# A change to a kernel

A Trainium2 kernel in raw Bass. Each change is traced through the code before it is run; then its result is given, and at the end why.

## The inputs

From the reference program:

~~~python
D_MODEL = 1024
BATCH = 1
SEQ = 256
DEPTH = 2
CHUNK = 64
HG_HEADS = 4
HG_DK = 128
HG_W = HG_HEADS * HG_DK
RET_HEADS = 4
RET_DK = 128
RET_DV = 256
RET_QK = RET_HEADS * RET_DK
RET_V = RET_HEADS * RET_DV
ML_HEADS = 4
ML_DK = 128
ML_DV = 256
ML_QK = ML_HEADS * ML_DK
ML_V = ML_HEADS * ML_DV
CONV_W = 4
D_FF = 4 * D_MODEL
EPS = 1e-6
GATE_CAP = 15.0
ROPE_BASE = 10000.0
N_EVEN = (DEPTH + 1) // 2
N_ODD = DEPTH // 2
EVEN_IN = 4 * HG_W + 2 * RET_QK + 2 * RET_V
EVEN_OUT = HG_W + RET_V
ODD_IN = 2 * ML_QK + 2 * ML_V + 2 * ML_HEADS
DEPTH_2 = 1
DN_HEADS = 4
DN_HEAD_DIM = 128
DN_WIDTH = DN_HEADS * DN_HEAD_DIM
DN_CONV = 4
DN_CHUNK = 64
MB_HEADS = 8
MB_HEAD_DIM = 64
MB_WIDTH = MB_HEADS * MB_HEAD_DIM
MB_BLOCK = 256
MB_TOPK = 3
MB_QCHUNK = 32
N_BRANCH = 2
IN_COLS = 4 * DN_WIDTH + 2 * DN_HEADS + 4 * MB_WIDTH + N_BRANCH * D_MODEL
NORM_EPS = 1e-6
_drawn_inputs = setup_inputs
def setup_inputs(seed=0):
    out = dict(first_inputs(seed))
    for name, value in second_inputs(seed + 1).items():
        if name != "x":
            out[name + "_2"] = value
    return out
def setup_inputs(seed=0):
    import zlib
    import numpy as np
    out = dict(_drawn_inputs(seed))
    spreads = {}
    factors = {'hg_lower_bound': 2.918,
     'od_conv_b': 7.428,
     'g_pre_2': 8.0,
     'g_post_2': 8.0,
     'a_log_2': 5.963,
     'dn_norm_g_2': 8.0}
    for name, (base, spread) in spreads.items():
        noise = np.random.default_rng([zlib.crc32(name.encode()), seed]).standard_normal(out[name].shape)
        drawn = base * np.exp(spread * noise) if base else spread * noise
        out[name] = jnp.asarray(drawn.astype(out[name].dtype))
    for name, factor in factors.items():
        out[name] = (out[name] * factor).astype(out[name].dtype)
    return out
~~~

## The kernel

This version passes the check below. Parts that the changes do not touch are left out, as marked.

~~~python
from contextlib import ExitStack
import numpy as np
import concourse.bass as bass
import concourse.mybir as mybir
from concourse.alu_op_type import AluOpType as ALU
F32 = mybir.dt.float32
F32R = mybir.dt.float32r
BF16 = mybir.dt.bfloat16
ACT = mybir.ActivationFunctionType
AX = mybir.AxisListType.X
P = 128
T = 256
TT = T // P
D = 1024
# ... lines 15 to 23 left out
def plan_tiles():
# ... lines 25 to 57 left out
    feature_major("bk", "w_in", 2056 + 512)
    token_major("bv", "w_in", 2056 + 1024)
    token_major("bz", "w_in", 2056 + 1536)
# ... lines 61 to 88 left out
def plan_lin():
# ... lines 90 to 101 left out
    g += ["n2a0", "n2a1", "dz", "*dk", "dq", "dv", "*drow", "*dbeta", "*dkt", "bq",
          "bk", "*dvt", "bv", "bz", "gd0", "*gate", "gd1", "*dyt", "*bt0", "*bt1", "*bt2",
# ... lines 104 to 107 left out
SPECIAL = {name[1:]: n for n, name in enumerate([g for g in _LIN if g[0] == "*"])}
def level_masks():
    s, t = np.arange(P)[:, None], np.arange(P)[None, :]
    masks = [s == t]
# ... lines 112 to 118 stand in the diff
    ident = np.eye(P, dtype=f)
    ones = np.ones((P, P), f)
    causal = np.concatenate([(s <= t), np.ones((P, P)), (s <= t)], 1).astype(f)
    below = np.where(t <= s, 0.0, NEG)
# ... lines 123 to 128 stand in the diff
    decay = [np.where(w >= 0, np.exp(np.log1p(-2.0 ** (-5 - h)) * np.maximum(w, 0)) * dk ** -0.5, 0.0) for h in range(H)]
    half = dk // 2
    freq = f(10000.0) ** (-np.arange(half, dtype=f) / f(half))
    ang = (np.arange(T, dtype=f)[None, :] * freq[:, None]).astype(f).astype(np.float64)
    cos, sin = np.cos(ang), np.sin(ang)
    even = {"decay": np.concatenate(decay, 1), "cos": np.concatenate([np.tile(cos, (2, 2))], 1),
            "sin": np.concatenate([np.tile(-sin, (1, 2)), np.tile(sin, (1, 2))], 0)}
    return table, {k: v.astype(f) for k, v in even.items()}
def offsets(table):
    at, out = 0, {}
# ... lines 139 to 153 left out
NCOL = _at
ROWS = ["n0post", "n0mpost", "n1post", "n1mpost", "bgate", "gpost"]
O_AT = dict(q=0, k=1024, v=2048, og=4096, w=6144, pt=7680, rows=9216, junk=13568, pre=15616, y=0)
S_AT = dict(k=0, q=1024, v=2048, bq=3072, qg=4096, vb=5120, D=6144, at=7168, X=8192, Y=9216, Pm=10240, am=11264,
# ... lines 158 to 163 stand in the diff
ARENA = 17920
E_AT = dict(qs=0, k=1024, b=2048, D=3072, Z0=4096, Z1=5120, scd=6144, sco=7168, vhg=7680, rq=8704, rk=9728,
            ghg=10752, rv=11776, gret=13824, swap_rq=13824, swap_rk=14848, even=15872, y=0, pt=3072, junk=4608)
LEAD = dict(xs=8192, bias=4096, z=11264, r=17664)
GATE = dict(z=0, src=16, mag=24, e=32, q=40, q2=48, sp=56, sum=64, ealog=72)
# ... lines 169 to 172 left out
def build(nc, weights, cols, rows, const, const_even, masks, x_in, out, stop=None):
    with ExitStack() as ctx:
        def sb(name, shape, dt=F32):
            return ctx.enter_context(nc.sbuf_tensor(name, shape, dt))
        def sem(name):
            return ctx.enter_context(nc.semaphore(name))
        raw_at = -(-nc.sbuf_base // 32) * 32
        raw = sb("raw", [P, RAW, TILE])
        w_lo = nc.alloc_sbuf_tensor_at("w_lo", [P, RAW, TILE], F32R, offset=raw_at)
        w_hi = sb("w_hi", [P, SPLIT, TILE], F32R)
        x = sb("x", [P, TT, D])
        h_both = sb("h_both", [P, 12, 2, T], F32R)
        h_hi, h_lo = h_both[:, :, 0, :], h_both[:, :, 1, :]
        f_hi = sb("f_hi", [P, 2, 4, T], F32R)
        f_lo = sb("f_lo", [P, 2, 4, T], F32R)
        rowbuf = sb("rowbuf", [P, D])
# ... lines 189 to 195 stand in the diff
        arena = sb("arena", [P, ARENA])
        lin = [ctx.enter_context(nc.psum_tensor(f"lin{i}", [P, 1024], F32)) for i in range(2)]
        acc = ctx.enter_context(nc.psum_tensor("acc", [P, 2048], F32))
# ... lines 199 to 202 left out
        def const_of(name, rows_=P):
            return cst[0:rows_, C_AT[name][0]:C_AT[name][1]]
        ident, ones = const_of("ident"), const_of("ones")
        def gate_part(part):
            return part[:, 0, :, :].rearrange("p c t -> p (c t)")
        whole_ones = f_hi[:, 1, 0, 0:P]
        def gate(name, n=8):
# ... lines 210 to 215 stand in the diff
        def low_block(name, i, b, off=0):
            a = S_AT[name] + off + 64 * i
            return arena[64 * b:64 * b + 64, a:a + 64]
        def own_blocks(ap, b, at=None):
            c = 64 * b if at is None else at
            return ap[64 * b:64 * b + 64, :].rearrange("p (n t) -> p n t", n=8)[:, :, c:c + 64]
        def by_tile(ap):
            return ap.rearrange("p (t h) -> p t h", t=TT)
        def ev(name, n=1024, off=0):
            return arena[:, E_AT[name] + off:E_AT[name] + off + n]
# ... lines 226 to 253 left out
        dve_step = sem("dve_step")
# ... lines 255 to 297 left out
        l2_done = sem("l2_done")
        erow_ready = sem("erow_ready")
        kbg_ready = sem("kbg_ready")
# ... lines 301 to 306 stand in the diff
        X_ready = sem("X_ready")
        Y_ready = sem("Y_ready")
        length_ready = sem("length_ready")
# ... lines 310 to 345 left out
            def after(s, n=1):
                seen[s.name] = seen.get(s.name, 0) + n
                eng.wait_ge(s, seen[s.name])
# ... lines 349 to 377 left out
        def _(sp):
# ... lines 379 to 382 left out
            for n in range(1, n_tiles):
# ... lines 384 to 387 left out
                elif n >= RAW:
# ... lines 389 to 399 left out
        def _(pool):
            pool.wait_ge(loaded[1], 16)
            pool.dma_start(msk[:, :], masks).then_inc(s_even, 16)
            pool.dma_start(arena[:, E_AT["even"]:E_AT["even"] + CE_W], const_even).then_inc(s_even, 16)
            for i in range({"even": 1, "mlp0": 2, "odd": 3, "mlp1": 4}.get(stop, 6)):
                if i == 5:
                    for o in range(1, 4):
                        pool.wait_ge(taps_ready, 1 + o)
                        at = S_AT["pre"] + (o - 1) * 1024
                        v, tap = (arena[:, a:a + 1024].rearrange("p (b t) -> p b t", b=4) for a in (S_AT["v"], at))
# ... lines 410 to 426 stand in the diff
                pool.dma_start(rowbuf[:, :], rows[i:i + 1, :].to_broadcast([P, D])).then_inc(s_row, 16)
        @block.tensor
        def _(pe):
# ... lines 430 to 479 left out
            def project_token_major(name, halves=(0, 1), token_tiles=(0, 1), between=None):
                if 0 in halves and 0 in token_tiles:
                    open_pair(name)
                for i in halves:
                    n = FIRST[name] + i
                    hi = high_tile(n)
                    for t in token_tiles:
                        o = pair(name)[:, t * 512:(t + 1) * 512]
                        for k in range(4):
                            w = slice(k * 512, (k + 1) * 512)
                            h = [part[:, t * P:(t + 1) * P] for part in chunk(4 * i + k)]
                            pe.matmul(o, h[0], hi[:, w], start=i == 0 and k == 0, stop=False)
                            pe.matmul(o, h[1], hi[:, w], start=False, stop=False)
                        if between and t == 0:
                            between()
                    lo = low_tile(n)
                    for t in token_tiles:
                        for k in range(4):
                            mm = pe.matmul(pair(name)[:, t * 512:(t + 1) * 512], chunk(4 * i + k)[0][:, t * P:(t + 1) * P],
                                           lo[:, k * 512:(k + 1) * 512], start=False, stop=i == 1 and k == 3)
                    if 1 in token_tiles:
                        mm.then_inc(tile_used, 1)
# ... lines 502 to 538 left out
            def transposes(names, src, first=0, to=None):
                for i, name in enumerate(names):
                    open_pair(name)
                    for c in range(4):
                        for t in range(TT):
                            at = c * T + t * P
                            mm = pe.transpose(pair(name)[:, at:at + P], src(first + 4 * i + c, t), ident)
                    mm.then_inc(lin_special, 1)
                late.extend(((first if to is None else to) + 4 * i, name) for i, name in enumerate(names))
            def turned(t, b, names, done, scaled=False):
# ... lines 549 to 554 left out
                for k in range(4 * b, 4 * b + 4):
                    at = LEAD["xs"] + t * D + k * P
                    src = arena[:, at:at + P] if scaled else x[:, t, k * P:(k + 1) * P]
# ... lines 558 to 721 left out
            def first_projection(name):
# ... lines 723 to 731 left out
                def low(ks):
                    for k in ks:
                        for b in range(2):
                            w = slice(k * 256 + b * P, k * 256 + (b + 1) * P)
                            mm = pe.matmul(pair(name)[:, b * T:(b + 1) * T], w_lo[:, 0, w], h_hi[:, k, :], start=False,
                                           stop=k == DC - 1 and b == 1)
                    return mm
# ... lines 739 to 747 left out
                low(range(4, 8)).then_inc(tile_used, 1)
# ... lines 749 to 857 left out
            def to_columns(which, base, first=0):
                for i, w in enumerate(which):
                    for t in range(TT):
                        at = first + (i * TT + t) * H
                        mm = pe.transpose(acc[:, at:at + H], row(w, base)[:, t * P:(t + 1) * P], ident[0:H, 0:H])
# ... lines 863 to 869 left out
            project_token_major("mv0", (0,), (0,))
            gate_sums()
            project_token_major("mv0", (0,), (1,))
            after(c_gate)
            turned_columns(GATE_ACC["row"], stat[:, 56:64]).then_inc(crow_done, 1)
            project_token_major("mv0", (1,))
            def maximum_columns():
                after(crow_ready)
                for t in range(TT):
                    at = GATE_ACC["m"] + t * H
                    mm = pe.transpose(acc[:, at:at + H], row(8)[:, t * P:(t + 1) * P], ident[0:H, 0:H])
                mm.then_inc(cols_done, 1)
            project_token_major("mv1", (0,), between=maximum_columns)
            after(cols_read)
            columns_as_rows("mrow", [96 + t * H + h for h in range(H) for t in range(TT)])
            project_token_major("mv1", (1,))
# ... lines 886 to 892 left out
            project_token_major("mo0")
# ... lines 894 to 907 left out
            project_token_major("mo1", (0,))
# ... lines 909 to 913 left out
            project_token_major("mo1", (1,), between=first_heads)
# ... lines 915 to 919 left out
            def at(name, n=P, off=0):
                return arena[:, S_AT[name] + off:S_AT[name] + off + n]
            def srow(i):
                return row(i, S_AT["rows"])
            def fill(name, half):
                (project_feature_major if name in ("dk", "dq", "dv", "bq", "bk") else project_token_major)(name, (half,))
            def sum_squares(src):
                after(l2_sq)
                for i in range(8):
                    for b in range(2):
                        mm = pe.matmul(acc[64 * b:64 * b + 64, i:i + 1], at(src, 64, i * P + 64 * b), ones[:, 0:1],
# ... lines 931 to 937 left out
            def head_transposes(name, src):
                open_pair(name)
                for t in range(TT):
                    for h in range(H):
                        i = t * H + h
                        mm = pe.transpose(pair(name)[:, i * P:(i + 1) * P], at(src, P, h * T + t * P), ident)
# ... lines 944 to 953 left out
            fill("dv", 0)
            after(erow_ready)
            to_columns((7, 8, 4, 3), S_AT["rows"], 512)
# ... lines 957 to 973 left out
                k = at("k", P, i * P)
                pe.matmul(acc[:, i * P:(i + 1) * P], k, k, start=True, stop=True)
                mm = pe.matmul(acc[:, 1024 + i * P:1024 + (i + 1) * P], k, at("q", P, i * P), start=True, stop=True)
# ... lines 977 to 1028 stand in the diff
                for part in (f_hi, f_lo):
                    mm = pe.matmul(pair("gate")[:, i * 512:(i + 1) * 512], whole_ones, gate_part(part)[:, i * 512:(i + 1) * 512],
                                   start=part is f_hi, stop=part is f_lo)
            mm.then_inc(lin_special, 1)
            after(Y_ready)
            after(kbg_ready)
            read_out(pe, "dvt")
            for h in range(H):
                pe.matmul(acc[:, h * P:(h + 1) * P], at("Y", P, h * T), at("vb", P, h * P), start=True, stop=True)
                mm = pe.matmul(acc[:, 512 + h * P:512 + (h + 1) * P], at("kbg", P, h * P), at("Y", P, h * T + P), start=True, stop=True)
            mm.then_inc(u_done, 1)
            for h in range(H):
                pe.matmul(acc[:, 1536 + h * P:1536 + (h + 1) * P], at("Y", P, h * T + P), at("vb", P, (H + h) * P),
# ... lines 1042 to 1061 left out
            fill("gd1", 0)
# ... lines 1063 to 1066 left out
            read_out(pe, "bk")
            for g in range(2):
                if g == 1:
                    project_token_major("gd1", (1,), (0,))
                    after(bs_ready)
                for i in range(4):
                    h = 4 * g + i
                    p0 = 64 * (h % 2)
                    q, k = (arena[p0:p0 + 64, S_AT[n] + (h // 2) * T:S_AT[n] + (h // 2 + 1) * T] for n in ("bq", "bk"))
# ... lines 1076 to 1078 left out
            project_token_major("gd1", (1,), (1,))
# ... lines 1080 to 1083 left out
            for g in range(3):
                open_pair(f"bt{g}")
                for i in range(8):
                    mm = pe.transpose(pair(f"bt{g}")[:, i * P:(i + 1) * P], at("s", P, (8 * g + i) * P), ident)
                mm.then_inc(lin_special, 1)
            fill("gm0", 0)
# ... lines 1090 to 1092 left out
            read_out(pe, "bv")
            for h in range(8):
                for t in range(TT):
                    for s in range(t + 1):
                        for b in range(2):
                            o = acc[64 * b:64 * b + 64, t * 512 + h * 64:t * 512 + (h + 1) * 64]
                            mm = pe.matmul(o, at("pt", 64, (3 * h + t + s) * P + 64 * b), at("bv", 64, s * 512 + h * 64),
                                           start=(s == 0), stop=(s == t))
            mm.then_inc(by_done, 1)
            fill("gm0", 1)
            fill("gm1", 0)
# ... lines 1104 to 1106 left out
            fill("gm1", 1)
# ... lines 1108 to 1142 left out
        def _(act):
# ... lines 1144 to 1146 left out
            def link(ins):
                steps[0] += 1
                ins.then_inc(act_step, 1)
                act.wait_ge(act_step, steps[0])
            def split_until(n):
                for j in range(split_next[0], min(n, n_tiles)):
# ... lines 1153 to 1158 left out
                    act.copy(w_hi[:, o % SPLIT, :], raw[:, j % RAW, :]).then_inc(hi_done, 1)
# ... lines 1160 to 1173 left out
            def squares(src, t, c):
                at = 4096 + t * D + c * 512
                act.activation(arena[:, at:at + 512], src, ACT.Square, accum_out=stat[:, 2 * t + c:2 * t + c + 1]).then_inc(ss_ready, 1)
# ... lines 1177 to 1185 left out
            def boundary(name, names, gain, bias=None):
# ... lines 1187 to 1196 left out
                def h_part(t, b):
                    after(xt_done)
                    for k in range(4 * b, 4 * b + 4):
                        src = pair(names[t])[:, k * P:(k + 1) * P]
# ... lines 1201 to 1249 left out
            def gate_rows_out():
                after(gates_done)
                act.copy(arena[0:16, CROSS:CROSS + T], acc[0:16, 1536:1536 + T]).then_inc(gate_rows, 1)
            def all_partitions_out():
                after(rb_done)
                act.copy(arena[:, LEAD["r"]:LEAD["r"] + T], acc[:, 1024:1024 + T]).then_inc(r_ready, 1)
# ... lines 1256 to 1273 left out
            def mlp(l):
# ... lines 1275 to 1278 left out
                for i in range(8):
# ... lines 1280 to 1283 left out
                    if i == 0:
                        after(turned_back)
                        act.copy(r, acc[:, 0:1024]).then_inc(relu_ready, 1)
                    else:
                        for j in range(2):
                            act.wait_ge(tile_used, ORDINAL[FIRST[name] + j] + 1)
                            act.copy(cross(j), part_of_pair(f"{name}.{j}", 1)).then_inc(cross_read, 1)
# ... lines 1291 to 1312 left out
            act.copy(w_hi[:, 0, 1024:2048], raw[:, 0, 1024:2048]).then_inc(hi_done, 1)
# ... lines 1314 to 1322 left out
            def gate_weights(name):
                act.copy(wg_hi, col(name, 0, 64).rearrange("p (k m) -> p k m", k=DC)).then_inc(wg_hi_ready, 1)
# ... lines 1325 to 1338 left out
            def swap_halves(name):
# ... lines 1340 to 1342 left out
                act.copy(to[64:128, :], pair(name)[0:64, :]).then_inc(swap_ready, 1)
# ... lines 1344 to 1406 left out
            def conv_silu(dst, bias=None):
                after(conv_ready)
                silu(dst, bias)
            def silu(dst, bias=None):
                for b in range(4):
                    d = arena[:, dst + b * T:dst + (b + 1) * T]
# ... lines 1413 to 1457 left out
            def at(name, n=1024, off=0):
                return arena[:, S_AT[name] + off:S_AT[name] + off + n]
            def srow(i):
                return row(i, S_AT["rows"])
# ... lines 1462 to 1472 left out
            conv_silu(S_AT["k"])
# ... lines 1474 to 1486 left out
            conv_silu(S_AT["q"])
# ... lines 1488 to 1490 left out
            act.copy(at("qg", 512), acc[:, 512:1024]).then_inc(deg_read, 1)
# ... lines 1492 to 1504 left out
            act.copy(at("beta"), pair("dbeta")[:, :]).then_inc(freed("dbeta"), 1)
# ... lines 1506 to 1510 left out
            taps(3)
            split_until(LAST["dv"] + 4)
            copy_out("bq", at("bq"), splits=False)
# ... lines 1514 to 1523 stand in the diff
            ins.then_inc(freed("dvt"), 1)
            evac = {4: "bv", 6: "bz"}
            for l in range(2, 8):
                if l == 2:
                    split_until(LAST["bq"] + 4)
                    act.wait_ge(qg_ready, 1)
                    copy_out("bk", at("bk"), splits=False)
                else:
# ... lines 1532 to 1540 stand in the diff
                if l == 5:
                    act.copy(whole_ones, ones)
                    act.copy(gate_part(f_hi), ada_acc[:, :, :].rearrange("p i c -> p (i c)")).then_inc(gate_cast, 1)
            copy_out("gd0", at("sig_gd0"), ACT.Sigmoid)
# ... lines 1545 to 1547 left out
            act.copy(at("S", 512), acc[:, 1024:1536]).then_inc(wt_ready, 1)
            load_root()
            after(o_done)
            head_squares(128, S_AT["vb"])
            split_until(LAST["gd0"] + 4)
            to_h(["dyt"], lambda k: col("dnn"), dst=f_hi[:, 1, :, :])
# ... lines 1554 to 1561 left out
            for g in range(3):
                filled(act, f"bt{g}")
                act.copy(at("pt", 1024, g * 1024), pair(f"bt{g}")[:, :]).then_inc(freed(f"bt{g}"), 1)
# ... lines 1565 to 1568 left out
            to_h(["byt"], lambda k: 1.0, dst=f_hi[:, 0, :, :])
# ... lines 1570 to 1578 left out
        def _(dve):
# ... lines 1580 to 1582 left out
            def link(ins):
                steps[0] += 1
                ins.then_inc(dve_step, 1)
                dve.wait_ge(dve_step, steps[0])
            def split_until(n):
                for j in range(split_next[0], min(n, n_tiles)):
                    r = raw[:, j % RAW, :]
                    if is_ada(j):
# ... lines 1591 to 1595 left out
                        for k in range(4):
# ... lines 1597 to 1600 left out
                            elif k < 3:
# ... lines 1602 to 1609 left out
                    dve.tensor_tensor(w_lo[:, j % RAW, :], r, hi.bitcast(F32), ALU.subtract).then_inc(tile_split, 1)
# ... lines 1611 to 1629 left out
            def to_h(names, gain, bias=None, dst=(h_hi, h_lo), first=0):
                for i, name in enumerate(names):
                    for c in range(4):
# ... lines 1633 to 1635 left out
                        src = pair(name)[:, c * T:(c + 1) * T]
                        hi = dst[0][:, k, :].bitcast(F32)
                        lo = dst[1][:, k, :]
                        if bias is None:
                            ins = dve.scalar_tensor_tensor(lo, src, gain(k), hi, ALU.mult, ALU.subtract)
                        else:
                            tmp = arena[:, 4096 + k * T:4096 + (k + 1) * T]
                            link(dve.tensor_scalar(tmp, src, gain(k), bias(k), ALU.mult, ALU.add))
                            ins = dve.tensor_tensor(lo, tmp, hi, ALU.subtract)
# ... lines 1645 to 1661 left out
            def boundary(name, names, gain, bias=None):
# ... lines 1663 to 1675 left out
                def h_part(t, b):
# ... lines 1677 to 1683 left out
                    def src(k):
# ... lines 1685 to 1694 left out
                    dve.tensor_tensor(lo, whole, hi.bitcast(F32), ALU.subtract).then_inc(ht_ready, 1)
# ... lines 1696 to 1770 left out
            def gate_weights(name):
                after(wg_hi_ready)
                w = col(name, 0, 64).rearrange("p (k m) -> p k m", k=DC)
                dve.tensor_tensor(wg_lo, w, wg_hi.bitcast(F32), ALU.subtract).then_inc(wg_ready, 1)
# ... lines 1775 to 1803 left out
            def diffs(l):
                m = (LEVELS + [128])[l - 1]
                if m < 64:
# ... lines 1807 to 1811 left out
                    dve.tensor_tensor(d[:, :, 0, :], edge, b[:, :, 0, :], ALU.subtract).then_inc(diff_ready, 1)
# ... lines 1813 to 1839 left out
            def keep(l):
# ... lines 1841 to 1845 left out
                if l == 7:
# ... lines 1847 to 1849 left out
                    dve.tensor_copy(own_blocks(ev("scd"), 0, 64), upper).then_inc(level_free, 1)
                    return
                src = acc[:, a:a + 512].rearrange("p (n t) -> p n t", n=8)
                msk_l = level_mask(l).rearrange("p (o t) -> p o t", o=1).to_broadcast([P, 8, 64])
                dve.copy_predicated(ev("sco", 512).rearrange("p (n t) -> p n t", n=8), msk_l, src).then_inc(level_free, 1)
# ... lines 1855 to 1861 left out
            def rope(name, dst):
# ... lines 1863 to 1871 left out
                dve.tensor_tensor(ev(dst), ev(dst), swap, ALU.add).then_inc(rope_ready, 1)
# ... lines 1873 to 1897 left out
            def scaled_heads(width, dst, heads, gate=None):
                for t in range(TT):
                    for h in heads:
                        i = t * H + h
                        src = acc[:, i * width:(i + 1) * width]
# ... lines 1903 to 1939 left out
            def mlp(l):
                split_until(past(f"up{l}_0", 2) + 1)
                every = arena[:, LEAD["r"]:LEAD["r"] + T].rearrange("p (o t) -> p o t", o=1).to_broadcast([P, 4, T])
                for i in range(8):
# ... lines 1944 to 1966 left out
                    dve.tensor_tensor(f_lo[:, i % 2, :, :], squares.rearrange("p (c t) -> p c t", c=4), f_hi[:, i % 2, :, :].bitcast(F32),
                                      ALU.subtract).then_inc(f_ready, 1)
# ... lines 1969 to 1974 left out
            def ada_columns(i):
# ... lines 1976 to 1979 left out
                else:
                    j = 4 * (i - 2)
                    dst = ada_col[:, 8 + j:12 + j]
                    dve.tensor_tensor(dst, p, col("bscale", j, 4), ALU.add).then_inc(freed(f"ada{i}"), 1)
# ... lines 1984 to 1992 left out
            def conv(name, pre, dst, weight, chunk, taps=4):
                read_out(dve, name)
                for j in reversed(range(taps)):
                    o = taps - 1 - j
                    for b in range(4):
                        src = arena[:, pre + b * T:pre + (b + 1) * T - o]
# ... lines 1999 to 2018 left out
                link(dve.tensor_scalar(q2, gate("src"), 0.0, None, ALU.max))
                link(dve.scalar_tensor_tensor(sp, sp, 2.0, q2, ALU.mult, ALU.add))
            z_acc = acc[:, GATE_ACC["z"]:GATE_ACC["z"] + 16]
            def magnitude():
                src = gate("src")
                dve.scalar_tensor_tensor(gate("mag"), src, -1.0, src, ALU.mult, ALU.max).then_inc(abs_ready, 1)
# ... lines 2025 to 2033 left out
            link(dve.tensor_scalar(by_tile(gate("src")), th[:, :, 4:8], -15.0, None, ALU.mult))
# ... lines 2035 to 2053 left out
            dve.tensor_tensor(stat[:, 64:72], gate("sum"), acc[:, GATE_ACC["m"]:GATE_ACC["m"] + 8], ALU.subtract).then_inc(cols_read, 1)
# ... lines 2055 to 2058 left out
            for h in range(H):
                src = pair("mrow")[:, h * T:(h + 1) * T]
# ... lines 2061 to 2067 left out
            cm = const_of("causal").rearrange("p (o t) -> p o t", o=1).to_broadcast([P, H, 384])
# ... lines 2069 to 2105 left out
            def at(name, n=1024, off=0):
                return arena[:, S_AT[name] + off:S_AT[name] + off + n]
            def srow(i):
                return row(i, S_AT["rows"])
            split_until(LAST["dz"] + 1)
            conv("dk", S_AT["pre"], S_AT["k"], "convd", 4)
            after(gates_summed)
            z16 = by_tile(gate("z", 16))
            bias = col("dtb", 0, 8).rearrange("p (o h) -> p o h", o=1).to_broadcast([P, TT, 8])
            dve.tensor_tensor(z16, by_tile(z_acc), bias, ALU.add).then_inc(z_gate, 1)
            dve.wait_ge(z_gate, 2)
            link(dve.tensor_copy(by_tile(gate("src")), z16[:, :, 4:8]))
# ... lines 2118 to 2120 left out
            ealog = gate("ealog", 4).rearrange("p (o h) -> p o h", o=1).to_broadcast([P, TT, 4])
            dve.scalar_tensor_tensor(by_tile(gate("sum")), by_tile(gate("sp")), -1.0, ealog, ALU.mult, ALU.mult).then_inc(sp_ready, 1)
            def over_blocks(m):
                return m.rearrange("p (o t) -> p o t", o=1).to_broadcast([P, 8, P])
# ... lines 2125 to 2132 left out
            def normalised(dst, scale):
                after(norm_done)
                dve.scalar_tensor_tensor(at(dst), at(dst), scale, acc[:, 1024:2048], ALU.mult, ALU.mult).then_inc(l2_done, 1)
            def decay_sums():
                after(crow_done)
                link(dve.tensor_tensor_scan(srow(7), const_of("reset", H), acc[0:H, GATE_ACC["row"]:GATE_ACC["row"] + T], 0.0,
                                            ALU.mult, ALU.add))
                g, less, whole, rest = (srow(i).rearrange("p (t a m) -> p t a m", t=TT, a=2) for i in (7, 8, 9, 2))
                def end(a):
                    return g[:, :, a, 63:64].to_broadcast([H, TT, 64])
                dve.tensor_tensor(less[:, :, 0, :], g[:, :, 0, :], end(0), ALU.subtract)
# ... lines 2144 to 2146 left out
                for a in range(2):
                    ins = dve.tensor_tensor(rest[:, :, a, :], end(1), less[:, :, a, :], ALU.subtract)
# ... lines 2149 to 2151 left out
            conv("dq", S_AT["pre"] + 1024, S_AT["q"], "convd", 0)
# ... lines 2153 to 2160 left out
            for h in range(H):
                for t in range(TT):
                    for a in range(2):
                        c = h * T + t * P + a * 64
                        j = 96 + (a * TT + t) * H + h
                        ins = dve.tensor_scalar(at("D", 64, c), pair("drow")[:, c:c + 64], stat[:, j:j + 1], 0.0, ALU.subtract, ALU.min)
# ... lines 2167 to 2180 left out
            d8 = at("D").rearrange("p (n t) -> p n t", n=8)
            link(dve.tensor_tensor(d8, d8, over_blocks(const_of("causal")[:, 0:P]), ALU.mult))
            read_out(dve, "dbeta")
            link(dve.tensor_tensor(at("at"), at("D"), at("beta"), ALU.mult))
# ... lines 2185 to 2196 stand in the diff
            dve.wait_ge(l2_done, 2)
            after(deg_read)
# ... lines 2199 to 2213 stand in the diff
                                      ALU.subtract).then_inc(gate_split, 1)
            after(u_done)
            dve.tensor_copy(at("v0", 512), acc[:, 0:512]).then_inc(v_ready, 1)
            ahead("gd0")
# ... lines 2218 to 2225 left out
            split_until(LAST["gd0"] + 4)
            to_h(["dyt"], lambda k: col("dnn"), dst=(f_hi[:, 1, :, :], f_lo[:, 1, :, :]))
            blk = const_of("block").rearrange("p (o t) -> p o t", o=1).to_broadcast([P, 4, 384])
# ... lines 2229 to 2250 left out
            gated(0, "gd0")
# ... lines 2252 to 2256 left out
            inv = stat[:, 0:16].rearrange("p (n o) -> p n o", o=1).to_broadcast([P, 16, 64])
            dve.tensor_tensor(y16, acc[:, 0:1024].rearrange("p (n d) -> p n d", d=64), inv, ALU.mult).then_inc(by_read, 1)
            after(by_read)
            read_out(dve, "bz")
            dve.tensor_tensor(at("ymb"), at("ymb"), at("bz"), ALU.mult).then_inc(o_used, 1)
            split_until(LAST["gm0"] + 4)
            to_h(["byt"], lambda k: 1.0, dst=(f_hi[:, 0, :, :], f_lo[:, 0, :, :]))
# ... lines 2264 to 2275 left out
def _host_layout(i):
# ... lines 2277 to 2281 left out
    mats = {k: np.asarray(v) for k, v in mats.items()}
    weights = np.empty((len(TILES), P, TILE), np.float32)
    for n, (_, kind, w, a, b) in enumerate(TILES):
# ... lines 2285 to 2287 left out
        elif kind == "B":
# ... lines 2289 to 2292 left out
    def chunks(v):
        return np.asarray(v).reshape(-1, P).T
    g = np.asarray(i["norm_g"])
    cols = np.zeros((P, NCOL), np.float32)
# ... lines 2297 to 2303 left out
    put("hlb", np.concatenate([chunks(r) for r in np.asarray(i["hg_lower_bound"])], 1))
# ... lines 2305 to 2308 left out
    put("convw", np.stack([chunks(r) for r in np.asarray(i["od_conv_w"][0])], 2).reshape(P, -1))
    put("convb", chunks(i["od_conv_b"][0]))
    put("convd", np.stack([chunks(r) for r in np.asarray(i["conv_w_2"][0])], 2).reshape(P, -1))
    b = np.asarray(i["b_ada_2"][0])
# ... lines 2313 to 2317 left out
    put("gateb", np.broadcast_to(np.asarray(i["od_gate_b"][0]).reshape(1, 8), (P, 8)))
    put("alog", np.broadcast_to(np.asarray(i["a_log_2"][0])[None, :], (P, 4)))
    put("dtb", np.broadcast_to(np.concatenate([np.zeros(4, np.float32), np.asarray(i["dt_bias_2"][0])])[None, :], (P, 8)))
    rows = np.stack([g[0, 1], g[0, 3], g[1, 1], g[1, 3], b[2 * D:], np.asarray(i["g_post_2"][0])])
    return {"weights": weights, "cols": cols, "rows": np.ascontiguousarray(rows),
            "const": np.concatenate(list(_C.values()), 1), "const_even": np.concatenate(list(_CE.values()), 1),
            "masks": level_masks(), "x_in": np.asarray(i["x"])}
def kernel(**inputs):
# ... lines 2326 to 2329 left out
    aps = {k: nc.dram_tensor(f"in_{k}", v.shape, mybir.dt.from_np(v.dtype), kind="ExternalInput").ap() for k, v in arrays.items()}
# ... lines 2331 to 2334 left out
~~~

## The check

Each version is built for the chip and then run in the instruction-level simulator with its race detector on. The run must end, and the outputs must be finite and agree with the reference within bounds. A version can fail by a data race, a semaphore race, a deadlock, NaN or inf, wrong values, a read of memory that it has not written, or a refusal by the build. The simulator fills memory that was never written with NaN and refuses most reads of bytes that still belong to an earlier tile.

## Change 1, to the kernel above

~~~diff
--- before.py
+++ after.py
@@ -112,7 +112,8 @@
     for m in LEVELS:
         masks.append((s // (2 * m) == t // (2 * m)) & (s % (2 * m) < m) & (t % (2 * m) >= m))
     out = [masks[1]] + [np.concatenate([m[0:64, 0:64], m[64:P, 64:P]], 0) for m in masks[0:7]]
-    return np.concatenate(out, 1).astype(np.uint16) * np.uint16(0x3F80)
+    small = [np.concatenate([m[r:r + 32, r:r + 32] for r in range(0, P, 32)], 0) for m in masks[0:6]]
+    return np.concatenate(out + small, 1).astype(np.uint16) * np.uint16(0x3F80)
 def constants():
     f = np.float32
     s, t = np.arange(P)[:, None], np.arange(P)[None, :]
@@ -123,6 +124,7 @@
     block = np.concatenate([below, np.zeros((P, P)), below], 1).astype(f)
     reset = np.broadcast_to(np.arange(T) % CHUNK != 0, (P, T)).astype(f)
     table = {"ident": ident, "ones": ones, "causal": causal, "block": block, "reset": reset,
+             "small": np.tile(np.eye(32, dtype=f), (4, 1)),
              "two": np.concatenate([np.tile(np.eye(8, dtype=f), (2, 1)), np.zeros((P - 16, 8), f)], 0)}
     dk = 128
     w = np.arange(T)[None, :] - np.arange(P)[:, None]
@@ -158,6 +160,7 @@
             qk=13312, z=14336, rows=15360,
             pre=10240,
             sqk=9216, sqq=8192, beta=8192,
+            ac=12288, X64=12544, Y32=8704,
             kbg=4608, ke=16640, v0=8192, v1=8704, S=10240, wt=10752,
             bk=1024, bv=2048, bz=0, grow=15360, sig_gd0=7168, sig_gd1=6144,
             ydn=11264, s=8192, pt=11264, ymb=7168, mix=4096, sig_gm0=8192, sig_gm1=9216)
@@ -189,7 +192,7 @@
         ada_acc = sb("ada_acc", [P, 2, 512])
         colbuf = sb("colbuf", [P, NCOL])
         cst = sb("cst", [P, C_W])
-        msk = sb("msk", [P, P + 7 * 64], mybir.dt.uint16)
+        msk = sb("msk", [P, P + 7 * 64 + 6 * 32], mybir.dt.uint16)
         stat = sb("stat", [P, 160])
         ada_col = sb("ada_col", [P, 16])
         gat = sb("gat", [P, 80])
@@ -210,6 +213,13 @@
             return gat[:, GATE[name]:GATE[name] + n]
         def level_mask(l):
             return msk[:, P + 64 * l:P + 64 * (l + 1)]
+        def small_mask(l):
+            at = P + 7 * 64 + 32 * l
+            return msk[:, at:at + 32].rearrange("p (o t) -> p o t", o=1)
+        def small_blocks(ap, r):
+            return ap[32 * r:32 * r + 32, :].rearrange("p (n t) -> p n t", n=8)[:, :, 32 * r:32 * r + 32]
+        def compact(ap, r):
+            return ap[32 * r:32 * r + 32, :].rearrange("p (n t) -> p n t", n=8)
         def low(name, b, off=0):
             a = S_AT[name] + off
             return arena[64 * b:64 * b + 64, a:a + 512]
@@ -301,6 +311,8 @@
         qg_ready = sem("qg_ready")
         at_ready = sem("at_ready")
         am_ready = sem("am_ready")
+        zero_ready = sem("zero_ready")
+        y_near = sem("y_near")
         p_done = sem("p_done")
         p_copied = sem("p_copied")
         lv_done = sem("lv_done")
@@ -410,17 +422,12 @@
                         pool.tensor_tensor(v[:, :, o:T], v[:, :, o:T], tap[:, :, 0:T - o], ALU.add).then_inc(v_conv, 1)
                         pool.wait_ge(v_conv, o)
                     pool.wait_ge(s_even, 32)
-                    for l in range(2, 7):
-                        if l == 2:
-                            pool.wait_ge(at_ready, 1)
-                        if l >= 4:
-                            pool.wait_ge(p_done, l - 2)
-                        for b in range(2):
-                            m = level_mask(l)[64 * b:64 * b + 64, :].bitcast(BF16).rearrange("p (o t) -> p o t", o=1)
-                            ins = pool.tensor_tensor(low("am", b, (l % 2) * 512).rearrange("p (n t) -> p n t", n=8),
-                                                     own_blocks(arena[:, S_AT["at"]:S_AT["at"] + 1024], b),
-                                                     m.to_broadcast([64, 8, 64]), ALU.mult)
-                        ins.then_inc(am_ready, 1)
+                    pool.memset(arena[:, S_AT["Y"]:S_AT["Y"] + 1024], 0.0)
+                    pool.memset(arena[0:64, S_AT["X64"]:S_AT["X64"] + 512], 0.0).then_inc(zero_ready, 1)
+                    pool.wait_ge(at_ready, 1)
+                    for l in range(2, 6):
+                        dst, src = (arena[:, a:a + 256].rearrange("p (n t) -> p n t", n=8) for a in (S_AT["am"] + (l - 2) * 256, S_AT["ac"]))
+                        pool.tensor_tensor(dst, src, small_mask(l).bitcast(BF16).to_broadcast([P, 8, 32]), ALU.mult).then_inc(am_ready, 1)
                     read_out(pool, "gate")
                 elif i > 0:
                     pool.wait_ge(x_done, 2 * TT * i)
@@ -977,52 +984,64 @@
             mm.then_inc(sc_done, 1)
             fill("bq", 0)
             fill("bq", 1)
-            fillers = [(n, i) for n in ("bk", "bv", "bz", "gd0") for i in range(2)]
-            fill(*fillers[0])
+            fill("bk", 0)
             after(silu_ready, 3)
             head_transposes("dvt", "v")
             after(at_ready)
-            after(Y_ready)
-            for i in range(8):
-                mm = pe.transpose(acc[:, i * P:(i + 1) * P], at("Y", P, i * P), ident)
-            mm.then_inc(p_done, 1)
-            fill(*fillers[1])
+            fill("bk", 1)
             def Y_block(i, b):
                 c = S_AT["Y"] + i * P + 64 * b
                 return arena[64 * b:64 * b + 64, c:c + 64]
             def out_block(bank, i, b):
                 c = bank * 512 + 64 * i
                 return acc[64 * b:64 * b + 64, c:c + 64]
-            for l in range(2, 7):
+            def small(name, i, r, off=0):
+                a = S_AT[name] + off + 32 * i
+                return arena[32 * r:32 * r + 32, a:a + 32]
+            def out_small(bank, i, r):
+                c = bank * 512 + 32 * i
+                return acc[32 * r:32 * r + 32, c:c + 32]
+            for l in range(2, 6):
+                name, j = ("bv", "bz")[(l - 2) // 2], l % 2
                 after(am_ready)
                 after(X_ready)
                 for i in range(8):
-                    for b in range(2):
-                        mm = pe.matmul(out_block(0, i, b), low_block("am", i, b, (l % 2) * 512), low_block("X", i, b),
-                                       start=True, stop=True)
+                    for r in range(4):
+                        mm = pe.matmul(out_small(0, i, r), small("am", i, r, (l - 2) * 256), small("X", i, r), start=True, stop=True)
                 mm.then_inc(p_done, 1)
-                fill(*fillers[l])
+                project_token_major(name, (j,), (0,))
                 after(p_copied)
-                if l > 2:
-                    after(Y_ready)
                 for i in range(8):
-                    for b in range(2):
-                        mm = pe.matmul(out_block(1, i, b), Y_block(i, b), low_block("Pm", i, b), start=True, stop=True)
+                    for r in range(4):
+                        mm = pe.matmul(out_small(2, i, r), small("Pm", i, r), small("Y32", i, r), start=True, stop=True)
                 mm.then_inc(lv_done, 1)
-                for i in range(8):
-                    for b in range(2):
-                        mm = pe.matmul(out_block(2, i, b), low_block("Pm", i, b), Y_block(i, b), start=True, stop=True)
-                mm.then_inc(lv_done, 1)
+                project_token_major(name, (j,), (1,))
             after(X_ready)
             for i in range(8):
-                mm = pe.matmul(out_block(0, i, 1), at("at", 64, i * P + 64)[0:64, :], low_block("X", i, 0), start=True, stop=True)
+                for b in range(2):
+                    c = S_AT["at"] + i * P + 64 * b + 32
+                    mm = pe.matmul(out_small(0, i, 2 * b + 1), arena[64 * b:64 * b + 32, c:c + 32], small("X", i, 2 * b), start=True, stop=True)
             mm.then_inc(p_done, 1)
-            fill(*fillers[7])
+            project_token_major("gd0", (0,), (0,))
+            after(p_copied)
+            for i in range(8):
+                for b in range(2):
+                    pe.matmul(out_small(2, i, 2 * b), small("Pm", i, 2 * b + 1), small("Y32", i, 2 * b + 1), start=True, stop=True)
+            for i in range(8):
+                mm = pe.matmul(out_small(1, i, 1), small("Y32", i, 1), small("Pm", i, 1), start=True, stop=True)
+            mm.then_inc(lv_done, 1)
+            project_token_major("gd0", (0,), (1,))
+            after(X_ready)
+            for i in range(8):
+                mm = pe.matmul(out_block(0, i, 1), at("at", 64, i * P + 64)[0:64, :], low_block("X64", i, 0), start=True, stop=True)
+            mm.then_inc(p_done, 1)
+            project_token_major("gd0", (1,), (0,))
             after(p_copied)
             after(Y_ready)
             for i in range(8):
                 mm = pe.matmul(out_block(2, i, 0), low_block("Pm", i, 1), Y_block(i, 1), start=True, stop=True)
             mm.then_inc(lv_done, 1)
+            project_token_major("gd0", (1,), (1,))
             open_pair("gate")
             after(gate_split)
             for i in range(2):
@@ -1514,10 +1533,6 @@
             act.wait_ge(v_conv, 3)
             silu(S_AT["v"])
             split_until(LAST["bq"] + 3)
-            after(p_done)
-            for b in range(2):
-                ins = act.copy(low("X", b).rearrange("p (n t) -> p n t", n=8), own_blocks(acc[:, 0:1024], b))
-            ins.then_inc(X_ready, 1)
             filled(act, "dvt")
             for i in range(8):
                 ins = act.activation(at("vb", P, i * P), pair("dvt")[:, i * P:(i + 1) * P], ACT.Copy, scale=stat[:, 128 + i:129 + i])
@@ -1532,9 +1547,15 @@
                     split_until(LAST["bq"] + 2 + l)
                 after(p_done)
                 if l < 7:
-                    act.copy(at("Pm", 512), acc[:, 0:512]).then_inc(p_copied, 1)
+                    act.copy(at("Pm", 256), acc[:, 0:256]).then_inc(p_copied, 1)
                 else:
                     act.copy(low("Pm", 1), acc[64:P, 0:512]).then_inc(p_copied, 1)
+                if l == 6:
+                    act.wait_ge(X_ready, 5)
+                    act.wait_ge(zero_ready, 1)
+                    for r in range(4):
+                        ins = act.copy(small_blocks(at("Y"), r), compact(at("Y32", 256), r))
+                    ins.then_inc(y_near, 1)
                 split_until(LAST["bq"] + 3 + l)
                 if l in evac:
                     copy_out(evac[l], at(evac[l]), ACT.Silu if l == 6 else ACT.Copy)
@@ -2185,12 +2206,17 @@
             split_until(LAST["dv"] + 2)
             after(sc_done)
             dve.tensor_tensor(at("qk"), at("D"), acc[:, 1024:2048], ALU.mult)
-            dve.tensor_tensor(at("at"), at("at"), acc[:, 0:1024], ALU.mult).then_inc(at_ready, 1)
+            link(dve.tensor_tensor(at("at"), at("at"), acc[:, 0:1024], ALU.mult))
+            for r in range(4):
+                ins = dve.tensor_copy(compact(at("ac", 256), r), small_blocks(at("at"), r))
+            ins.then_inc(at_ready, 1)
+            dve.wait_ge(at_ready, 1)
+            y8, a8 = (at(n, 256).rearrange("p (n t) -> p n t", n=8) for n in ("Y32", "ac"))
+            link(dve.tensor_tensor(y8, a8, small_mask(1).bitcast(BF16).to_broadcast([P, 8, 32]), ALU.mult))
+            eye = const_of("small").rearrange("p (o t) -> p o t", o=1).to_broadcast([P, 8, 32])
+            link(dve.tensor_tensor(y8, eye, y8, ALU.subtract))
+            dve.transpose(at("X", 256), at("Y32", 256)).then_inc(X_ready, 1)
             split_until(LAST["dv"] + 3)
-            dve.wait_ge(at_ready, 1)
-            y8, a8 = (at(n).rearrange("p (n t) -> p n t", n=8) for n in ("Y", "at"))
-            link(dve.tensor_tensor(y8, a8, over_blocks(msk[:, 0:P].bitcast(BF16)), ALU.mult))
-            dve.tensor_tensor(y8, over_blocks(ident), y8, ALU.subtract).then_inc(Y_ready, 1)
             split_until(LAST["bq"] + 3)
             q3 = at("q").rearrange("p (h t) -> p h t", h=H)[:, :, P:T]
             qg = at("qg", 512).rearrange("p (h t) -> p h t", h=H)
@@ -2199,15 +2225,28 @@
             dve.tensor_tensor(qg, q3, qg, ALU.mult).then_inc(qg_ready, 1)
             for l in range(2, 8):
                 split_until(LAST["bq"] + 3 + l)
-                if l < 7:
-                    after(lv_done)
-                    dve.tensor_tensor(at("X", 512), at("X", 512), acc[:, 512:1024], ALU.subtract).then_inc(X_ready, 1)
+                if l == 6:
+                    dve.wait_ge(X_ready, 5)
+                    dve.wait_ge(zero_ready, 1)
+                    x64 = arena[:, S_AT["X64"]:S_AT["X64"] + 512]
+                    for r in range(2):
+                        dst = x64[32 * r:32 * r + 32, :].rearrange("p (n t) -> p n t", n=8)[:, :, 32 * r:32 * r + 32]
+                        dve.tensor_copy(dst, compact(at("X", 256), r))
                 after(lv_done)
-                for b in range(2 if l < 7 else 1):
-                    y = own_blocks(at("Y"), b, None if l < 7 else 64)
-                    p = acc[64 * b:64 * b + 64, 1024:1536].rearrange("p (n t) -> p n t", n=8)
-                    ins = dve.tensor_tensor(y, y, p, ALU.subtract)
-                ins.then_inc(Y_ready, 1)
+                if l < 6:
+                    link(dve.tensor_tensor(at("Y32", 256), at("Y32", 256), acc[:, 1024:1280], ALU.subtract))
+                    dve.transpose(at("X", 256), at("Y32", 256)).then_inc(X_ready, 1)
+                elif l == 6:
+                    dst = x64[32:64, :].rearrange("p (n t) -> p n t", n=8)[:, :, 0:32]
+                    dve.tensor_scalar(dst, compact(acc[:, 512:768], 1), -1.0, None, ALU.mult).then_inc(X_ready, 1)
+                    dve.wait_ge(y_near, 1)
+                    for b in range(2):
+                        dst = at("Y")[64 * b:64 * b + 32, :].rearrange("p (n t) -> p n t", n=8)[:, :, 64 * b + 32:64 * b + 64]
+                        ins = dve.tensor_scalar(dst, compact(acc[:, 1024:1280], 2 * b), -1.0, None, ALU.mult)
+                    ins.then_inc(Y_ready, 1)
+                else:
+                    p = acc[0:64, 1024:1536].rearrange("p (n t) -> p n t", n=8)
+                    dve.tensor_scalar(own_blocks(at("Y"), 0, 64), p, -1.0, None, ALU.mult).then_inc(Y_ready, 1)
                 if l == 5:
                     after(gate_cast)
                     dve.tensor_tensor(gate_part(f_lo), ada_acc[:, :, :].rearrange("p i c -> p (i c)"), gate_part(f_hi).bitcast(F32),
~~~

### Trace

1. Hunks in order.
- Masks and constants: `small` masks widen `msk` by 6*32 columns; the new constant `small` is a 32-wide identity on four quadrants.
- `S_AT`: adds `ac=12288, X64=12544, Y32=8704`.
- Helpers: `small_mask`, `small_blocks`, `compact`. New semaphores `zero_ready`, `y_near`.
- Pool: two memsets (Y, and X64 on partitions 0-63), then four 32-wide `am` products. The waits on `p_done` go.
- PE: the starting transpose of Y goes. Levels 2-5 run in 32x32 blocks in banks 0 and 2, level 6 in banks 0, 1 and 2, level 7 in banks 0 and 2. The fillers are split by token tile.
- ACT: the X evacuation goes, `Pm` copies shrink to 256, and level 6 expands Y32 into Y.
- DVE: compacts `at` into `ac`, builds Y32 and X, transposes each level, and assembles X64 and Y.

2. Semaphore totals.
- `p_done`: PE gives 4+1+1 = 6, and ACT waits at l=2..7, 6 times. The removed seventh increment went with the removed ACT wait.
- `p_copied`: 6 by ACT, 6 PE waits.
- `lv_done`: 4+1+1 = 6 by PE; DVE has one `after(lv_done)` per level, 6.
- `X_ready`: DVE gives 1, then 4 at l=2..5 (5), then 1 at l=6 (6). PE waits for 1..4 in the loop, 5 at level 6, 6 at level 7. ACT's increment is gone, so DVE is the only source.
- `Y_ready`: DVE gives 1 at l=6 and 1 at l=7. PE waits for 1 at level 7 and 2 before `u_done`.
- `am_ready`: four increments, four waits.
All balance.

3. Is there a wait cycle at level 6? ACT copies `Pm` with `p_copied`, then waits `X_ready` 5 and `zero_ready` 1. Both come earlier: DVE gives the fifth X_ready at l=5, and Pool's memsets need no later event. DVE waits `y_near` after `lv_done`, and PE's level-6 matmuls need only `p_copied`, which ACT gave first. No cycle in the printed lines.

4. PSUM. For l=2..5, `out_small(0, i, r)` has partitions 32r as both operands and output, so each row tile writes its own quadrant. At level 6 the outputs are quadrants 1 and 3 of bank 0, quadrants 0 and 2 of bank 2, and quadrant 1 of bank 1. The Trainium skill's PSUM page forbids different row tiles in one bank and quadrant together; here each quadrant of a bank has one row tile within a group. Bank 0 is reused only after `X_ready`, which follows ACT's copy through `p_copied`. Bank 2 is reused after DVE's read in the same way. Every product is a single `start=True, stop=True` matmul, so no partial sum can be lost.

5. Operands. DVE inputs such as `at("Y32", 256)` and `acc[:, 1024:1280]` both start at partition 0. The l=6 reads `compact(acc[:, 512:768], 1)` and their destinations start in quadrant 1. The copies into `ac` use the same quadrant on both sides. Pool touches SBUF only. The 32-wide DVE transpose matches the block size of the VectorE page. No illegal operand appears.

6. Who wrote each new region? Y32 (8704..8960) lies within `beta` (8192..9216). Its last reader is the linked `at("D"), at("beta")` product on DVE, so that closes. X (8192..8448) closes likewise. `am` is 4*256 from 11264, ending at 12288. X64 ends at 13056, below `qk=13312`. Within X64, the upper-right 32x32 is zero from the memset, the two diagonal blocks come from X, and the lower-left comes from bank 1. All 64x64 elements are written before level 7.

7. What occupied 12288 before? `pre=10240`, and Pool's loop has `for o in range(1, 4)` with `at = S_AT["pre"] + (o - 1) * 1024`. The trips read 10240..11264, 11264..12288 and, for o=3, 12288..13312. The view `tap[:, :, 0:T - o]` with four blocks of 256 takes columns 12288..12541 in block 0. `ac` is 12288..12544. So Pool's third addition reads exactly the bytes where DVE now places `ac`, and the tap written there must stay until then.

8. For X64 (12544..13056) the same tap is overlaid by Pool's own memset. It follows `pool.wait_ge(v_conv, o)` with o=3, which closes that overlay. The Y memset (9216..10240) overlays `sqk`, which PE's `sum_squares` reads. The printed `fill("dv", 0)` stands after the sum-of-squares definitions, and Pool's third `taps_ready` value follows the dv projection; the exact calls are left out.

9. Is DVE's write of `ac` ordered after Pool's third tap read? DVE runs `read_out(dve, "dbeta")`, the `D*beta` product, `split_until(LAST["dv"] + 2)`, `after(sc_done)`, the `qk` product, the linked `at` product, then `dve.tensor_copy(compact(at("ac", 256), r), ...)`. None of these printed lines waits on `v_conv`.
Through PE: `sc_done` rises before `fill("bq", 0)`, while PE meets `after(silu_ready, 3)` only after bq and the first half of bk. So PE's wait for the finished v comes later than the increment DVE uses.
Through ACT: `act.copy(at("beta"), ...)` precedes `taps(3)`, and `act.wait_ge(v_conv, 3)` is later still. Waiting for beta therefore gives no order on taps(3) or the Pool addition.
Through the split: a tile of w_hi can order DVE after some ACT copy, but ACT's own wait for Pool comes after `split_until(LAST["dv"] + 4)`, beyond the tiles DVE needs here.

10. Does Pool's `at_ready` wait help? It orders Pool's `am` products after DVE's copies, not DVE's copies after Pool's tap read. `zero_ready`, which does follow `v_conv` 3, is waited on by DVE only at l=6. The engines are independent processors without a semaphore between them, as the Trainium skill's overview states. The old code had no such hazard: Pool, itself past `v_conv`, wrote `am` at 11264, and ACT wrote `Pm` at 10240 only after its v_conv wait.

11. The bodies of `taps` and the DVE lines before the beta product are left out; a hidden wait on `v_conv` 3 in those DVE lines would close the hazard. The old layout gave DVE no need for one, since Y and `qk` lie outside 10240..13312.

12. Weighing: counts, PSUM quadrants and operands hold. The standing fault is the unordered pair on 12288..12544: Pool's o=3 read, and probably ACT's tap write, against DVE's `ac` write. The race detector should report it whatever the timing; wrong v or `ac` values would be its consequence. The forecast is a data race.

Verdict before the run: it fails with a data race (chance of passing: 21 in 100).

### Result

The version failed with a data race.

~~~text
RaceCondition: Single-core race (core 0)
WRITE(arena) without proper synchronization with prior op WRITE(arena) which is Activation instruction #447, but this WRITE is only synchronized with Activation instructions through #437.
Prior Instruction I-7019 : ACT Activation out=[dt.float32@arena_set+12288:[[17920, 128], [1, 256]]] in=[dt.float32@arena_set+12288:[[17920, 128], [1, 256]], 0, dt.float32@colbuf_set+130:[[318, 128], [1, 1]], 0] func=ActivationFunctionType.Copy 
Current Instruction I-8523 : DVE TensorCopy wait:S[dve_step]>=158 out=[dt.float32@arena_set+12288:[[17920, 32], [1, 256]]] in=[dt.float32@arena_set+7168:[[17920, 32], [128, 8], [1, 32]]] 
~~~

## Trying a fix

Step 9 found it, and step 7 gave the bytes. Current I-8523 is DVE's first `ac` copy, at 12288; prior I-7019 is ACT's tap write there, Activation instruction #447, while DVE is ordered only through #437. Step 12 put Pool's read first and this write second.

~~~diff
--- before.py
+++ after.py
@@ -2208,4 +2208,5 @@
             dve.tensor_tensor(at("qk"), at("D"), acc[:, 1024:2048], ALU.mult)
             link(dve.tensor_tensor(at("at"), at("at"), acc[:, 0:1024], ALU.mult))
+            dve.wait_ge(v_conv, 3)
             for r in range(4):
                 ins = dve.tensor_copy(compact(at("ac", 256), r), small_blocks(at("at"), r))
~~~

Pool's third `v_conv` increment follows its own tap read, and that read follows ACT's `taps(3)`, so one wait orders `ac` after both. The count reaches exactly 3, and ACT already waits for it. The new risk is a deadlock, if left-out lines before `taps(3)` need a later DVE split; that is unlikely, since ACT's printed `split_until(LAST["dv"] + 4)` comes after the taps. A second hidden race is the other risk. Chance of passing: 82 in 100.

The patched version passed the check.

The run confirms that the message is gone and that the wait brings no deadlock in the simulator; the patched version was not run on a chip. The wait cures the fault for this layout. It gives up the overlap of DVE's compaction with Pool's third addition. Columns 8960..9216, inside `beta` and past Y32, look free in the printed lines and were another candidate place for `ac`; that layout was not run. That the third `v_conv` follows ACT's tap write, and that a deadlock was unlikely, rested partly on left-out lines.

## Why change 1 failed

A write needs waits that order it after every earlier access to its bytes by another engine, and a wait on an instruction that the other engine runs before its access does not give that order. The message's "only synchronized with Activation instructions through" states that rule. Before the change DVE wrote nothing in the tap buffers at this point; ACT and Pool, both past `v_conv`, did.

A chip could be harmed: the Trainium skill's overview makes engines independent without semaphores, so a late ACT scale would damage `ac`, or the tap that Pool adds would be lost (not run).

The trace in hindsight. The forecast was right, with the right buffer and missing order. Steps 7 and 9 decided it. The message names ACT's tap write; the trace led with Pool's read, which the message does not name, and called ACT's write only probable.

Step 7, "reads exactly the bytes", is false: 253 of the 256 columns are read.

Step 3, "need only `p_copied`", is false for the first level-6 products: PE runs them after the fifth `X_ready`, and ACT's copy waits for their `p_done`. That `X_ready` comes from DVE at l=5, so there is still no cycle in the printed lines.

Step 4 says "in one bank and quadrant"; the AWS rule quoted on the PSUM page says bank, and only the measured error is per bank and quadrant. The chip's answer for four row tiles in separate quadrants stays open. Its "in the same way" for bank 2 does not hold at level 7: DVE raises the sixth `X_ready` before it reads bank 2, and PE's `after(Y_ready)` gives the order there.

Steps 8 and 11 leaned on left-out lines. The failing run settles step 11: no hidden wait covers #447. The patched version passed with one wait added, so the check found no further fault in the counts, the quadrants or the operands.

To carry over. When a new buffer is laid over an arena range that other engines fill and read in stages, expand the range of every trip of the old user and find a wait on the new writer that follows the last access by each of those engines, directly or through a chain of waits; a wait on an earlier instruction of the same engine is not enough.
